# A change to a kernel

A Trainium2 kernel in Tile. Each change is traced through the code before it is run; then its result is given, and at the end why.

## The inputs

From the reference program:

~~~python
D_MODEL = 2048
BATCH = 1
SEQ = 512
DEPTH = 1
CTX_LEN = 256
GRID_W = 64
EPS = 1e-6
GLA_HEADS = 4
GLA_DK = 256
GLA_DV = 512
GLA_KEY = GLA_HEADS * GLA_DK
GLA_VAL = GLA_HEADS * GLA_DV
GLA_RANK = 16
GLA_GATE_NORM = 16.0
GLA_CHUNK = 64
RNN_WIDTH = D_MODEL
RNN_BLOCKS = 16
RNN_BLOCK_W = RNN_WIDTH // RNN_BLOCKS
CONV_W = 4
CONV_PAD = (2, 1)
LRU_C = 8.0
IN_SIZES = (GLA_KEY, GLA_KEY, GLA_VAL, GLA_VAL, GLA_RANK, GLA_RANK, RNN_WIDTH, RNN_WIDTH, D_MODEL, D_MODEL)
D_IN = sum(IN_SIZES)
kernel_name = "hybrid_gla_rglru_parallel_prefix_block"
_drawn_inputs = setup_inputs
def setup_inputs(seed: int = 0) -> dict:
    key = jax.random.key(seed)
    ks = jax.random.split(key, 24)
    f32 = jnp.float32
    nrm = lambda k, shape, fan_in: jax.random.normal(k, shape, f32) * fan_in ** -0.5
    x = jax.random.normal(ks[0], (BATCH, SEQ, D_MODEL), f32)
    c = jax.random.normal(ks[1], (BATCH, D_MODEL), f32)
    ctx = jax.random.normal(ks[2], (BATCH, CTX_LEN, D_MODEL), f32)
    c_ctx = jax.random.normal(ks[3], (D_MODEL,), f32)
    w_ada = nrm(ks[4], (DEPTH, D_MODEL, 3 * D_MODEL), D_MODEL) * 0.5
    b_ada = 0.02 * jax.random.normal(ks[5], (DEPTH, 3 * D_MODEL), f32)
    g_norm = 1.0 + 0.05 * jax.random.normal(ks[6], (DEPTH, D_MODEL), f32)
    w_in = nrm(ks[7], (DEPTH, D_MODEL, D_IN), D_MODEL)
    w_gla_a = nrm(ks[8], (DEPTH, 2, GLA_RANK, GLA_KEY), GLA_RANK)
    b_gla_a = 0.5 * jax.random.normal(ks[9], (DEPTH, 2, GLA_KEY), f32)
    g_gla_out = 1.0 + 0.05 * jax.random.normal(ks[10], (DEPTH, GLA_DV), f32)
    w_conv = nrm(ks[11], (DEPTH, CONV_W, RNN_WIDTH), CONV_W)
    b_conv = 0.02 * jax.random.normal(ks[12], (DEPTH, RNN_WIDTH), f32)
    w_rg_a = nrm(ks[13], (DEPTH, 2, RNN_BLOCKS, RNN_BLOCK_W, RNN_BLOCK_W), RNN_BLOCK_W)
    b_rg_a = 0.1 * jax.random.normal(ks[14], (DEPTH, 2, RNN_WIDTH), f32)
    w_rg_x = nrm(ks[15], (DEPTH, 2, RNN_BLOCKS, RNN_BLOCK_W, RNN_BLOCK_W), RNN_BLOCK_W)
    b_rg_x = 0.1 * jax.random.normal(ks[16], (DEPTH, 2, RNN_WIDTH), f32)
    u = jax.random.uniform(ks[17], (DEPTH, 2, RNN_WIDTH), f32, minval=0.9, maxval=0.999)
    a0 = u ** (1.0 / LRU_C)
    lam = jnp.log(a0) - jnp.log1p(-a0)
    w_o_gla = nrm(ks[18], (DEPTH, GLA_VAL, D_MODEL), GLA_VAL)
    w_o_rnn = nrm(ks[19], (DEPTH, RNN_WIDTH, D_MODEL), RNN_WIDTH)
    b_merge = 0.1 * jax.random.normal(ks[20], (DEPTH, 2 * D_MODEL), f32)
    w_out = nrm(ks[21], (DEPTH, D_MODEL, D_MODEL), D_MODEL)
    g_final = 1.0 + 0.05 * jax.random.normal(ks[22], (D_MODEL,), f32)
    return {"x": x, "c": c, "ctx": ctx, "c_ctx": c_ctx, "w_ada": w_ada, "b_ada": b_ada, "g_norm": g_norm,
            "w_in": w_in, "w_gla_a": w_gla_a, "b_gla_a": b_gla_a, "g_gla_out": g_gla_out, "w_conv": w_conv,
            "b_conv": b_conv, "w_rg_a": w_rg_a, "b_rg_a": b_rg_a, "w_rg_x": w_rg_x, "b_rg_x": b_rg_x, "lam": lam,
            "w_o_gla": w_o_gla, "w_o_rnn": w_o_rnn, "b_merge": b_merge, "w_out": w_out, "g_final": g_final}
def setup_inputs(seed=0):
    import zlib
    import numpy as np
    out = dict(_drawn_inputs(seed))
    spreads = {}
    factors = {'g_norm': 2.753,
     'g_gla_out': 8.0,
     'b_rg_a': 8.0,
     'b_rg_x': 6.343,
     'b_merge': 4.399,
     'b_conv': 2.809}
    for name, (base, spread) in spreads.items():
        noise = np.random.default_rng([zlib.crc32(name.encode()), seed]).standard_normal(out[name].shape)
        drawn = base * np.exp(spread * noise) if base else spread * noise
        out[name] = __import__('jax').numpy.asarray(drawn.astype(out[name].dtype))
    for name, factor in factors.items():
        out[name] = (out[name] * factor).astype(out[name].dtype)
    return out
~~~

## The kernel

This version passes the check below. Parts that the changes do not touch are left out, as marked.

~~~python
import concourse.bass as bass
import concourse.tile as tile
from concourse import mybir
from concourse.masks import make_identity
F32 = mybir.dt.float32
F32R = mybir.dt.float32r
AF = mybir.ActivationFunctionType
ALU = mybir.AluOpType
PSUM = bass.MemoryType.PSUM
DRAM = bass.MemoryType.DRAM
P = 128
D = 2048
KT = 16
TX = 512
TC = 256
TA = TX + TC
EPS = 1e-6
WAIT = "wait"
PC_C, PC_CC, PC_SH, PC_SC, PC_GN = 0, 16, 32, 48, 64
PC_BA, PC_GO, PC_WC, PC_BC = 80, 96, 100, 164
PC_BRA, PC_BRX, PC_LAM, PC_BM = 180, 212, 244, 276
NPAR = 308
W_K = 0
W_V = 16
W_R = 48
W_GR = 80
W_Q = 112
W_G = 128
W_M8 = 160
W_M9 = 192
W_OR = 224
W_OG = 256
W_OUT = 288
N_W = 320
START_BLOCKS = [[0], [1], [2], [3]] + [[k, k + 1] for k in range(4, KT, 2)]
VALUES_AT = [(), (("w", 0),), (), (("w", 1),), (), (("n", 4),), (), (("w", 3), ("n", 5))]
class Piece:
    def __init__(self, src, mm=None, post=None, conv=None, pre=None, n=1024):
        self.src, self.mm, self.post, self.conv, self.pre, self.n = src, mm, post, conv, pre, n
        self.hi = self.lo = self.raw = self.raws = self.before = None
class Kern:
    def __init__(self, tc, a, out):
        self.tc, self.nc, self.a, self.out = tc, tc.nc, a, out
        self.side = []
        self.pend = ()
        self.T = {"pe": 0.0, "dve": 0.0, "act": 0.0}
        self.rdy = {}
        self.table = None
        self.lim, self.slack = 4.0, 1.0
        self.conv_done = self.gr_done = self.q_done = self.heads_done = 0
    @staticmethod
    def _n(ap):
        n = 1
        for s in ap.shape[1:]:
            n *= s
        return n
    def _op(self, eng, cost, out, *ins):
        t = max([self.T[eng]] + [self.rdy.get(i.name, 0.0) for i in ins if not isinstance(i, (float, int))])
        self.T[eng] = t + cost
        self.rdy[out.name] = t + cost + 0.1
    TABLE = {AF.Sigmoid: "sig", AF.Exp: "exp", AF.Tanh: "exp", AF.Sqrt: "sqrt", AF.Ln: "ln"}
    def act(self, out, in_, func=AF.Copy, **kw):
        t = self.TABLE.get(func, self.table)
        sw = 1.3 if t != self.table else 0.0
        self.table = t
        self._op("act", self._n(in_) / 1200.0 + 0.2 + sw, out, in_)
        if "accum_out" in kw:
            self.rdy[kw["accum_out"].name] = self.T["act"] + 0.1
        return self.nc.scalar.activation(out=out, in_=in_, func=func, **kw)
    def tt(self, out, in0, in1, op):
        self._op("dve", self._n(out) / 960.0 + 0.08, out, in0, in1)
        return self.nc.vector.tensor_tensor(out=out, in0=in0, in1=in1, op=op)
    def ts(self, out, in0, s1, s2=None, op0=ALU.mult, op1=None):
        self._op("dve", self._n(out) / 960.0 + 0.08, out, in0, s1)
        if op1 is None:
            return self.nc.vector.tensor_scalar(out=out, in0=in0, scalar1=s1, scalar2=None, op0=op0)
        return self.nc.vector.tensor_scalar(out=out, in0=in0, scalar1=s1, scalar2=s2, op0=op0, op1=op1)
    def stt(self, out, in0, s, in1, op0, op1):
        self._op("dve", self._n(out) / 960.0 + 0.08, out, in0, in1)
        return self.nc.vector.scalar_tensor_tensor(out=out, in0=in0, scalar=s, in1=in1, op0=op0, op1=op1)
    def scan(self, out, a, u, init):
        self._op("dve", self._n(out) / 480.0 + 0.08, out, a, u)
        return self.nc.vector.tensor_tensor_scan(
            out=out, data0=a, data1=u, initial=init, op0=ALU.mult, op1=ALU.add
        )
    def side_load(self, out, in_):
        self.rdy[out.name] = self.T["pe"] + 7.0
        self.nc.sync.dma_start(out=out, in_=in_)
    def dep(self, *tiles):
        return tuple(t.name for t in tiles)
    def hilo(self, hi, lo, src):
        self.act(hi, src)
        self.tt(lo, src, hi.bitcast(F32), ALU.subtract)
    def mm(self, out, lhsT, rhs, start, stop, share=1):
        n = self._n(rhs)
        self._op("pe", (n / 2400.0 + 0.003 if n >= 256 else 0.213) / share, out, lhsT, rhs)
        self.nc.tensor.matmul(out, lhsT=lhsT, rhs=rhs, start=start, stop=stop, skip_group_check=True)
    def mm3(self, out, w, x, start, stop):
        (wh, wl), (xh, xl) = w, x
        self.mm(out, wh, xh, start, False)
        self.mm(out, wh, xl, False, False)
        self.mm(out, wl, xh, False, stop)
    def rstd(self, out, ss, n, tmp):
        v, y = tmp[:, 0], tmp[:, 1]
        self.ts(v, ss, 1.0 / n, EPS, ALU.mult, ALU.add)
        self.act(y, v, AF.Sqrt)
        self.nc.vector.reciprocal(out=y, in_=y)
        self.tt(out, y, y, ALU.mult)
        self.tt(out, out, v, ALU.mult)
        self.ts(out, out, -0.5, 1.5, ALU.mult, ALU.add)
        self.tt(out, out, y, ALU.mult)
    def load(self, p):
        if p.pre:
            p.pre()
        raws = p.raws or self.raws
        p.raw = raws[self.nraw % len(raws)].tile([P, 1024], F32, tag="raw", name="raw")
        self.nraw += 1
        self.nc.sync.dma_start(out=p.raw[:, 0:p.n], in_=p.src)
    def do_split(self, p):
        if p.conv:
            p.conv(p.raw)
        else:
            p.hi = self.ring.tile([P, 1024], F32R, tag="whi", name="whi")
            p.lo = self.ring.tile([P, 1024], F32R, tag="wlo", name="wlo")
            self.hilo(p.hi[:, 0:p.n], p.lo[:, 0:p.n], p.raw[:, 0:p.n])
    def run_side(self, force=False):
        T = self.T
        while self.side:
            if not force:
                if max(T["dve"], T["act"]) - T["pe"] > self.lim:
                    return
                if any(self.rdy.get(n, 0.0) + self.slack > T["pe"] for n in self.pend):
                    return
            try:
# ... lines 135 to 145 left out
    def zipg(*gens):
        gens = list(gens)
        while gens:
            for g in list(gens):
                try:
                    yield next(g)
                except StopIteration:
                    gens.remove(g)
    def need(self, done):
        while not done():
            assert self.side
            self.run_side(True)
    def flush_side(self):
        while self.side:
            self.run_side(True)
    def prime(self, pieces):
        self.primed = len(pieces)
        for p in pieces:
            self.load(p)
        return lambda: [self.do_split(p) for p in pieces]
    def run(self, pieces):
        n = len(pieces)
        nl = ns = self.primed
        real = [i for i, p in enumerate(pieces) if p.mm]
        for j, i in enumerate(real):
            target = real[min(j + 2, len(real) - 1)] + 1
            if j + 2 >= len(real):
                target = n
            while ns < target:
                while nl < min(n, ns + 1):
                    self.load(pieces[nl])
                    nl += 1
                self.do_split(pieces[ns])
                ns += 1
            while nl < n and nl - ns < len(pieces[nl].raws or self.raws):
                self.load(pieces[nl])
                nl += 1
            p = pieces[i]
            if p.before:
                p.before()
# ... lines 186 to 190 left out
    def g_feat(self, w0, evac, ctx, pre=None):
        st = {}
        ps = []
        def mk(pi):
            def mm(hi, lo):
                if pi == 0:
                    st["x"] = [self.px.tile([P, 512], F32, tag="px", name="px") for _ in range(2)]
                    if ctx:
                        st["c"] = self.pc.tile([P, 2, 256], F32, tag="pc", name="pc")
                h = hi.rearrange("p (k c) -> p k c", c=256)
                l = lo.rearrange("p (k c) -> p k c", c=256)
                for seg in ((0, 1) if ctx else (0,)):
                    for kk in range(4):
# ... lines 204 to 206 left out
                        for ct in range(2):
# ... lines 208 to 210 left out
                            else:
                                self.mm3(st["c"][:, ct, :], w, (self.chi[:, k, :], self.clo[:, k, :]),
                                         k == 0 and ct == 0, k == KT - 1)
            return mm
        def post():
            for ct in range(2):
                evac(ct, st["x"][ct], st["c"][:, ct, :] if ctx else None)
# ... lines 218 to 220 left out
    def g_tok(self, w0, evac):
        st = {}
        ps = []
        def mk(pi):
            def mm(hi, lo):
                if pi == 0:
                    st["x"] = [self.px.tile([P, 2, 256], F32, tag="px", name="px") for _ in range(2)]
                    st["c"] = self.pc.tile([P, 2, 256], F32, tag="pc", name="pc")
                h = hi.rearrange("p (k c) -> p k c", c=256)
                l = lo.rearrange("p (k c) -> p k c", c=256)
                for seg in range(3):
                    for kk in range(4):
# ... lines 233 to 235 left out
                        for j in range(2):
# ... lines 237 to 240 left out
                            self.mm3(o[:, j, :], (xh[:, k, t0:t0 + P], xl[:, k, t0:t0 + P]),
                                     (h[:, kk, :], l[:, kk, :]), k == 0 and j == 0, k == KT - 1)
            return mm
        for pi in range(4):
            ps.append(Piece(self.a["w"][w0 + pi], mk(pi), (lambda: evac(st["c"], *st["x"])) if pi == 3 else None))
        return ps
    def g_head(self, w0, evac):
        st = {}
        ps = []
        def mk(pi):
            def mm(hi, lo):
                if pi == 0:
                    st["o"] = [self.px.tile([P, 512], F32, tag="px", name="px") for _ in range(4)] + \
                              [self.pc.tile([P, 512], F32, tag="pc", name="pc") for _ in range(2)]
# ... lines 255 to 269 left out
    def build(self):
        tc, nc, a = self.tc, self.nc, self.a
        pools = {}
        def open_pool(name, **kw):
            cm = tc.tile_pool(name=name, **kw)
            pools[name] = cm
            return cm.__enter__()
        def close_pool(name):
            pools.pop(name).__exit__(None, None, None)
# ... lines 279 to 281 left out
        raw = open_pool("raw", bufs=2)
# ... lines 283 to 286 left out
        self.pc = open_pool("pc", bufs=2, space=PSUM)
        self.ps = open_pool("ps", bufs=1, space=PSUM)
        self.kS = dram.tile([8, P, TA], F32, tag="kS", name="kS")
        self.vS = dram.tile([4, P, 6, 512], F32, tag="vS", name="vS")
        self.yS = dram.tile([8, P, 2, 512], F32, tag="yS", name="yS")
        self.oS = dram.tile([8, P, 2, 512], F32, tag="oS", name="oS")
        self.gS = dram.tile([32, P, 512], F32, tag="gS", name="gS")
        self.rS = dram.tile([1, D], F32, tag="rS", name="rS")
        self.par = const.tile([P, NPAR], F32, name="par")
        self.ident = const.tile([P, P], F32, name="ident")
        self.ones = const.tile([P, 1], F32, name="ones")
        self.cp = const.tile([P, 32], F32, name="cp")
# ... lines 299 to 302 left out
        self.xhi = xp.tile([P, KT, TX], F32R, tag="xhi", name="xhi")
        self.xlo = xp.tile([P, KT, TX], F32R, tag="xlo", name="xlo")
        cpool = open_pool("cx", bufs=1)
        self.chi = cpool.tile([P, KT, TC], F32R, tag="chi", name="chi")
        self.clo = cpool.tile([P, KT, TC], F32R, tag="clo", name="clo")
# ... lines 308 to 311 left out
        def to_rnn():
# ... lines 313 to 315 left out
            self.mask = late.tile([P, 384], F32, name="mask")
            self.lax = late.tile([P, TA], F32R, name="lax")
# ... lines 318 to 321 left out
            self.gacc = rp.tile([P, 1024], F32, tag="gacc", name="gacc")
            for n, w, d, m in (("wh", 512, F32R, 1), ("wl", 512, F32R, 1), ("wr", 512, F32, 1), ("gr", TX, F32, 3),
                               ("sgr", TX, F32, 2), ("stg", 512, F32, 2), ("grow", 512, F32, 1), ("xr", TA, F32, 3),
                               ("xh", TA, F32R, 1), ("xc", TA, F32, 1), ("xl", TA, F32R, 1)):
                rp.tile([P, w], d, tag=n, name=n + "0", bufs=m)
# ... lines 327 to 329 left out
        for j in range(8):
            main += self.g_feat(W_R + 4 * j, self.evac_r(j), True)
            main += self.g_feat(W_GR + 4 * j, self.evac_gr(j), False)
            for kind, i in VALUES_AT[j]:
                if kind == "w":
                    main += self.g_head(W_V + 8 * i, self.evac_head(i))
                else:
                    main += self.g_tok(W_V + 4 * i, self.evac_v(i))
        gp = self.gate_pieces()
        mixed = []
        for i, p in enumerate(main):
            mixed.append(p)
            if i >= 20 and i % 2 == 0 and gp:
                mixed.append(gp.pop(0))
        first = pcs + mixed + gp
        def to_gla():
            self.flush_side()
            close_pool("rnn")
            close_pool("cx")
            self.st = open_pool("st", bufs=3)
            self.gl = open_pool("gla", bufs=1)
            self.side.append(self.gla_all())
            self.lim, self.slack = 3.0, 1.5
# ... lines 353 to 363 left out
        R = {}
        def swap():
            self.flush_side()
            close_pool("gla")
            self.yp = yp = open_pool("yp", bufs=1)
            R["y"] = [yp.tile([P, KT, 512], F32R, tag=t, name=t) for t in ("yhi", "ylo")]
            self.m1 = yp.tile([P, KT, 512], F32, tag="m1", name="m1")
        def swap_x():
            R["o"] = [xp.tile([P, KT, 512], F32R, tag=t, name=n) for t, n in (("xhi", "ohi"), ("xlo", "olo"))]
        def swap_m():
            self.mhi, self.mlo = [self.yp.tile([P, KT, 512], F32R, tag=t, name=n)
                                  for t, n in (("yhi", "mhi"), ("ylo", "mlo"))]
        def conv(r, i):
            def f(raw):
                hi, lo = R[r]
                self.hilo(hi[:, 2 * i:2 * i + 2, :].rearrange("p a t -> p (a t)"),
                          lo[:, 2 * i:2 * i + 2, :].rearrange("p a t -> p (a t)"), raw)
            return f
        def flat(t, i):
            return t[i].rearrange("p a t -> p (a t)")
        cy = [Piece(flat(self.yS, i), conv=conv("y", i), pre=swap if i == 0 else None) for i in range(8)]
        co = [Piece(flat(self.oS, i), conv=conv("o", i), pre=swap_x if i == 0 else None) for i in range(8)]
        n = len(main) - 8
        for i in range(8):
            main.insert(n + 2 * i + 1, cy[i])
# ... lines 389 to 407 left out
    def start(self, sp, raw0, raw, prime):
        nc, a, T = self.nc, self.a, self.T
        par = self.par
        INF = 1e9
        SW = 0.18
        LAG = 0.5
        def at(eng, cost, *deps):
            T[eng] = max(T[eng], *deps) + cost if deps else T[eng] + cost
            return T[eng] + 0.08
        dma = [2.0]
        def fetch(out, src, eng=nc.sync, dep=0.0):
            eng.dma_start(out=out, in_=src)
            n = self._n(out)
            dma[0] = max(dma[0], dep) + n * 0.00125
            return dma[0] + 1.9
        sgm = sp.tile([P, 2, 16], F32, name="sgm")
        self.cs = self.sm.tile([P, 2, 16], F32, name="cs", bufs=1)
        S = sp.tile([P, KT, 32], F32, name="S")
# ... lines 426 to 431 left out
        sc1 = sp.tile([P, 16], F32, name="sc1")
# ... lines 433 to 435 left out
        AB = sp.tile([P, KT, 2, 2], F32, name="AB")
        tok = [sp.tile([P, 1024], F32, name=f"tok{i}") for i in range(12)]
        width = TX, TC
        rms = [sp.tile([P, n], F32, name=f"rms{n}") for n in width]
        ones = sp.tile([P, P], F32, name="ones")
# ... lines 441 to 443 left out
        hot = []
        rk = {}
        last = [None]
        def pe(kind, cost, *deps):
            sw = SW if last[0] != kind and "pa" in (kind, last[0]) else 0.0
            last[0] = kind
            return at("pe", cost + sw, *deps)
        def poll():
            n = 0
            while n < len(todo):
                if todo[n][0]() <= T["pe"]:
                    todo.pop(n)[1]()
# ... lines 456 to 458 left out
            while max(T["dve"], T["act"]) <= T["pe"] + LAG:
                ok = [i for i in idle if i[0]() <= T["pe"]]
                if not ok:
                    break
                idle.remove(ok[0])
                ok[0][1]()
            loads()
        tok_ok = [INF] * 2
        px_done = [0] * 8
        sb_free = [0.0]
        pr0 = self.px.tile([P, 4, 2], F32, tag="px", name="pr")
        half = []
        def load_tok(i, d):
            t = fetch(tok[i], a["xT"][i] if i < 8 else a["ctxT"][i - 8], dep=d)
            (idle if i >= 8 else todo).append((lambda: t, lambda: squares(i, t)))
        def squares(i, t):
            if i < 8:
                q = self.ring.tile([P, 1024], F32R, tag="whi", name="sq").bitcast(F32)
                nc.scalar.activation(out=q, in_=tok[i], func=AF.Square)
                e = at("act", 1.06, t)
                if i % 2 == 0:
                    half.append(self.ring.tile([P, 1024], F32R, tag="wlo", name="sh").bitcast(F32)[:, 0:512])
# ... lines 481 to 490 left out
            for j in range(2):
                x = tok[i][:, j * 512:j * 512 + 512]
                if i == 8 and j == 0:
                    nc.scalar.activation(out=acc, in_=x, func=AF.Square)
                    f = at("act", 0.63, t)
# ... lines 496 to 504 left out
        def sums(i, h, r):
            for j in range(4):
                nc.tensor.matmul(pr0[:, j, :], lhsT=h[:, j * P:(j + 1) * P], rhs=ones[:, 0:2],
                                 start=i == 1 and j == 0, stop=i == 7, skip_group_check=True)
            t = pe("pr", 1.87, r)
            if i == 7:
                rstd(0, pr0, t)
        def sums_c(r):
            pr = self.ps.tile([P, 2, 2], F32, tag="sb", name="pr")
            for j in range(2):
                nc.tensor.matmul(pr[:, j, :], lhsT=rms[1][:, j * P:(j + 1) * P], rhs=ones[:, 0:2], start=True, stop=True)
            rstd(1, pr, pe("pr", 0.45, r, sb_free[0]))
        def rstd(s, pr, t):
            n = width[s] // P
            q = sp.tile([P, 4], F32, tag="rq", name="rq")[:, 0:n]
            self.rstd(q, pr[:, :, 0], D, sp.tile([P, 2, 4], F32, tag="rt", name="rt")[:, :, 0:n])
# ... lines 521 to 525 left out
            g = sp.tile([P, 512], F32, tag="hf", name="diag", bufs=2)
# ... lines 527 to 531 left out
        def spread(s, g, r):
            w = width[s]
            pool, tag = (self.ps, "sb") if s else (self.px, "px")
            pr = pool.tile([P, w], F32, tag=tag, name="pr")
            nc.tensor.matmul(pr, lhsT=ones, rhs=g[:, 0:w], start=True, stop=True)
            t = pe("pr", w / 600 + 0.05, r)
            nc.scalar.activation(out=rms[s], in_=pr, func=AF.Copy)
            tok_ok[s] = at("act", w / 1200 + 0.18, t + 0.4)
            if s:
                sb_free[0] = tok_ok[s]
        blocks = START_BLOCKS
        pieces = [(b, i) for b, ks in enumerate(blocks) for i in range(4 * len(ks))]
        slots = [(0.0, raw0.tile([P, 1024], F32, name=f"araw{i}")) for i in range(4)] + [(0.0, t) for t in tok[8:12]]
        araw = {}
        nada, nload = [0], [0]
        order = [("tok", i) for i in range(8)]
        for n in range(len(pieces)):
            order.append(("ada", n))
            if n in (3, 7):
# ... lines 551 to 553 left out
        def loads():
            while nload[0] < len(order):
                kind, n = order[nload[0]]
                if kind == "ada":
                    f = [s for s in slots if n < 24 or all(s[1] is not t for t in tok[8:12])]
                    if not f:
                        return
                    slots.remove(f[0])
                    d, t = f[0]
                    araw[n] = t, fetch(t, a["wss"][n], dep=d)
                elif kind == "tok":
                    d = 0.0
                    if n >= 8:
                        f = [s for s in slots if s[1] is tok[n]]
                        if not f or px_done[0] < 2:
                            return
                        slots.remove(f[0])
# ... lines 571 to 576 left out
        def ada_ready():
            n = nada[0]
            if n >= len(pieces):
                return INF
            b, i = pieces[n]
            w = n + len(blocks[b]) - 1
            if w not in araw:
                return INF
            return max(araw[w][1], pa_free[0] if i == 0 else 0.0)
        def ada():
            b = pieces[nada[0]][0]
            m = len(blocks[b])
            w = 256 * m
            kn = 1024 // w
            for _ in range(m):
                n = nada[0]
                i = pieces[n][1]
                raw_, r = araw.pop(n)
                if i == 0:
                    self.pa = self.ps.tile([P, w], F32, tag="sa", name="pa")
                for kk in range(kn):
                    k = kn * i + kk
                    q = k % 4
                    nc.tensor.matmul(self.pa[32 * q:32 * q + 32], lhsT=S[:, k, :], rhs=raw_[:, kk * w:(kk + 1) * w],
                                     start=k < 4, stop=k >= KT - 4, skip_group_check=True)
                slots.append((pe("pa", 0.45, r, pa_free[0] if i == 0 else 0.0), raw_))
                nada[0] += 1
            if i == 4 * m - 1:
                row = sp.tile([P, 512], F32, tag="hf", name="row", bufs=2)
                nc.scalar.activation(out=row[:, 0:w], in_=self.pa, func=AF.Copy)
                r = pa_free[0] = at("act", w / 1200 + 0.18, T["pe"] + 0.3)
                hot.append((lambda: max(r, sb_free[0]), lambda: mod(b, row, r)))
        def mod(b, row, r):
            m = len(blocks[b])
            pm = self.ps.tile([P, 2 * m, 4, 32], F32, tag="sb", name="pm")
            for j in range(2 * m):
                nc.tensor.transpose(pm[:, j, :, :].rearrange("p q c -> p (q c)"), row[:, j * P:(j + 1) * P], self.ident)
            t = pe("pm", 0.22 * m, r, sb_free[0])
            ms = sp.tile([P, 4, 4, 2], F32, tag="ms", name="ms")
            m4 = sp.tile([P, 4, 2, 2], F32, tag="m4", name="m4")
            m2 = sp.tile([P, 4, 2], F32, tag="m2", name="m2")
# ... lines 618 to 631 left out
        def modulate(k, s, r):
# ... lines 633 to 641 left out
            nc.vector.scalar_tensor_tensor(out=lo[:, k, :], in0=x, scalar=b, in1=hi[:, k, :].bitcast(F32), op0=ALU.add,
                                           op1=ALU.subtract)
            rk[k, s] = t = at("dve", w / 960 + 0.22, t)
            if s == 0:
                px_done[k // 2] += 1
                if px_done[k // 2] == 2 and k > 1:
                    slots.append((t, tok[k // 2]))
        LX = [("x", i) for i in range(6)]
        LC = [("c", i) for i in range(4)]
        fifo = []
        for k in range(KT - 2):
            fifo += [(0, (k,), LX[i:i + 2]) for i in (0, 2, 4)]
        fifo += [(0, (KT - 2, KT - 1), [u]) for u in LX]
        X6, X7 = ("x", 6), ("x", 7)
        for k in range(KT - 2):
            fifo += [(1, (k,), u) for u in (LC[0:2], LC[2:4], [X6, X7])]
        fifo += [(1, (KT - 2, KT - 1), [u]) for u in [X6] + LC + [X7]]
        left = {}
        for c, ks, us in fifo:
            for k in ks:
                left[c, k] = left.get((c, k), 0) + 1
        wk, bank = {}, {}
        kraw = {}
# ... lines 665 to 668 left out
        def load_key(eng):
            n = nkload[0]
            if n < 2 * KT:
                w = cols[n // KT]
                t = raw.tile([P, 1024], F32, tag="raw", name="kraw")
                kraw[n] = t, fetch(t[:, 0:w], a["w"][W_K + n % KT][:, 0:w], eng, kfree[n % 2])
                nkload[0] += 1
                ksplit_soon()
        def ksplit_soon():
            n = nksplit[0]
            if n in kraw and gone[0] >= n - 2:
                r = kraw[n][1]
                todo.append((lambda: r - 0.3, lambda: ksplit(n)))
                nksplit[0] += 1
        def ksplit(n):
            t, r = kraw.pop(n)
            hi = self.ring.tile([P, 1024], F32R, tag="whi", name="khi")
            lo = self.ring.tile([P, 1024], F32R, tag="wlo", name="klo")
# ... lines 687 to 696 left out
        def place(u):
            s, i = u
            if s == "x":
                return ("px", i) if i < 4 else ("pc", i % 2)
            return "px", i
        nst = [0]
        def evac(u):
            s, i = u
            dst = tok[1 + nst[0] // 2][:, nst[0] % 2 * 512:nst[0] % 2 * 512 + 512]
            nst[0] += 1
            nc.scalar.activation(out=dst, in_=bank.pop(u), func=AF.Copy, scale=0.0625)
            bfree[place(u)] = at("act", 0.62)
            if s == "x":
                nc.sync.dma_start(out=self.kS[i][:, TC:TA], in_=dst)
            else:
                for j in range(2):
                    nc.sync.dma_start(out=self.kS[2 * i + j][:, 0:TC], in_=dst[:, j * 256:j * 256 + 256])
        def key_ready():
            if not fifo:
                return INF
            c, ks, us = fifo[0]
            t = 0.0
            for k in ks:
                t = max(t, wk[c, k][2] if (c, k) in wk else INF)
                for s, i in us:
                    t = max(t, rk.get((k, 0 if s == "x" else 1), INF))
            if c and ks[0] == 0:
                t = max([t] + [bfree.get(place(u), INF) for u in us])
            return t
        def key():
            r = key_ready()
            c, ks, us = fifo.pop(0)
            for u in us:
                s, i = u
                if ks[0] == 0:
                    bfree.pop(place(u), None)
                    pool = place(u)[0]
                    bank[u] = (self.px if pool == "px" else self.pc).tile([P, 512], F32, tag=pool, name="k" + s)
                for k in ks:
                    hi, lo, _ = wk[c, k]
                    for e in range(1 if s == "x" else 2):
# ... lines 738 to 742 left out
                        for m, (l, x) in enumerate(((hi, xh), (hi, xl), (lo, xh))):
                            nc.tensor.matmul(o, lhsT=l[:, w], rhs=x[:, k, :], start=k == 0 and m == 0 and e == 0,
                                             stop=k == KT - 1 and m == 2, skip_group_check=True)
                    r = pe("k", 0.69 if s == "x" else 0.71, r)
                if ks[-1] == KT - 1:
# ... lines 748 to 756 left out
        while nada[0] < len(pieces) or hot or fifo:
            poll()
            cand = []
            now = T["pe"]
            if hot:
                cand.append((hot[0][0](), 0))
            kr = key_ready()
            cand.append((kr, 2))
            landed = sum(r <= now for _, r in araw.values())
            if not (fifo and kr <= now and last[0] != "pa" and landed < min(3, len(pieces) - nada[0])):
                cand.append((ada_ready(), 1))
            t0 = max(now, min(c[0] for c in cand))
            pend = [t[0]() for t in todo] + [max(t[0](), T["dve"] - LAG, T["act"] - LAG) for t in idle]
            if t0 > now and pend and min(pend) < t0 and min(pend) > now:
                T["pe"] = min(pend)
                continue
            assert t0 < INF, (now, cand, pend, len(fifo))
            which = min((p for r, p in cand if r <= t0))
            if which == 0:
                hot.pop(0)[1]()
            elif which == 1:
                ada()
            else:
                key()
            if primed is None and nksplit[0] == 2 * KT and not kraw:
                primed = prime()
            if primed and len(fifo) <= 3:
                primed()
                primed = False
        for t in todo + idle:
            t[1]()
    def la_pieces(self):
        st = {}
        ps = []
        for pi in range(2):
            def conv(raw, pi=pi):
                st[pi] = self.ring.tile([P, 1024], F32R, tag="whi", name="wla")
                self.act(st[pi], raw)
                h = st[pi].rearrange("p (k c) -> p k c", c=P)[:, :, 96:P]
                self.tt(h, raw.rearrange("p (k c) -> p k c", c=P)[:, :, 96:P], h.bitcast(F32), ALU.subtract)
            def mm(hi, lo, pi=pi):
                if pi == 0:
                    st["x"] = self.px.tile([P, 512], F32, tag="px", name="px")
                    st["c"] = self.pc.tile([P, 256], F32, tag="pc", name="pc")
                h = st[pi].rearrange("p (k c) -> p k c", c=P)
                for kk in range(8):
                    k = pi * 8 + kk
                    for o, xh, xl in ((st["x"], self.xhi, self.xlo), (st["c"], self.chi, self.clo)):
                        self.mm(o, h[:, kk, :], xh[:, k, :], k == 0, False)
                        self.mm(o[0:96], h[:, kk, 0:96], xl[:, k, :], False, k == KT - 1)
                    yield
            def post():
                for dst, src in ((self.lax[:, 0:TC], st["c"]), (self.lax[:, TC:TA], st["x"])):
                    self.act(dst, src)
                    self.tt(dst[64:96], src[64:96], dst[64:96].bitcast(F32), ALU.subtract)
            ps.append(Piece(self.a["wla"][pi], mm, post if pi == 1 else None, conv=conv))
        return ps
    def evac_v(self, j):
        def f(c, x0, x1):
            h, o = j // 2, (j % 2) * 256
            for i, t in enumerate((c, x0, x1)):
                s = self.rp.tile([P, 512], F32, tag="stg", name="vt", bufs=2).rearrange("p (a c) -> p a c", a=2)
                self.act(s, t)
                self.nc.gpsimd.dma_start(out=self.vS[h, :, 2 * i:2 * i + 2, o:o + 256], in_=s)
        return f
    def evac_head(self, h):
        def f(t, x):
            s = self.rp.tile([P, 512], F32, tag="stg", name="vt", bufs=2)
            self.act(s, x)
            self.nc.gpsimd.dma_start(out=self.vS[h, :, (t + 2) % 6, :], in_=s)
        return f
    def evac_r(self, j):
        def f(ct, x, c):
            self.need(lambda: self.conv_done >= 2 * j + ct - 2)
            xr = self.rp.tile([P, TA], F32, tag="xr", name="xr", bufs=3)
            self.act(xr[:, 0:TC], c)
            self.act(xr[:, TC:TA], x)
            self.xr[2 * j + ct] = xr
        self.xr = getattr(self, "xr", {})
        return f
    def evac_gr(self, j):
        self.gr = getattr(self, "gr", {})
        def f(ct, x, c):
            self.need(lambda: self.gr_done >= 2 * j + ct - 2)
            g = self.rp.tile([P, TX], F32, tag="gr", name="gr", bufs=3)
            self.act(g, x)
            self.gr[2 * j + ct] = g
            self.side.append(self.rnn_block(2 * j + ct))
        return f
    def decay_consts(self):
        lam = self.par[:, PC_LAM:PC_LAM + 32]
        e, z, z2, w = (self.rp.tile([P, 32], F32, name=f"cp{i}") for i in range(4))
# ... lines 849 to 866 left out
    def rnn_block(self, b):
        nc, rp, par = self.nc, self.rp, self.par
        xr, gr = self.xr.pop(b), self.gr.pop(b)
        wr = rp.tile([P, 512], F32, tag="wr", name="wr")
        wh = rp.tile([P, 512], F32R, tag="wh", name="wh")
        wl = rp.tile([P, 512], F32R, tag="wl", name="wl")
        self.side_load(wr, self.a["wrg"][b])
        xc = rp.tile([P, TA], F32, tag="xc", name="xc")
# ... lines 875 to 877 left out
        for j, s in ((0, -2), (1, -1), (3, 1)):
            for lo, hi in ((0, TC), (TC, TA)):
                d0, d1 = max(lo, lo - s), min(hi, hi - s)
                self.stt(xc[:, d0:d1], xr[:, d0 + s:d1 + s], t(j), xc[:, d0:d1], ALU.mult, ALU.add)
            yield 0
        self.conv_done = b + 1
        xh = rp.tile([P, TA], F32R, tag="xh", name="xh")
        xl = rp.tile([P, TA], F32R, tag="xl", name="xl")
# ... lines 886 to 889 left out
        for m in range(4):
            yield self.dep(xl, wl, *g)
            px = self.ps.tile([P, 512], F32, tag="sa", name="rx")
            pcx = self.ps.tile([P, 256], F32, tag="sb", name="rc")
# ... lines 894 to 896 left out
            o = rp.tile([P, TA], F32, tag=f"g{m}", name=f"g{m}")
# ... lines 898 to 903 left out
        sgr = rp.tile([P, TX], F32, tag="sgr", name="sgr", bufs=2)
# ... lines 905 to 909 left out
        for d in range(2):
            r = g[2 * d]
            c = self.cp[:, 16 * d + b:16 * d + b + 1]
            av = rp.tile([P, TA], F32, tag=f"a{d}", name=f"a{d}")
# ... lines 914 to 917 left out
            sq = rp.tile([P, TA], F32, tag="sq", name="sq")
# ... lines 919 to 943 left out
                def conv(raw, hf=hf, k=k):
                    s, acc = self.cs[:, 0, k:k + 1], self.gacc
                    if k == 0:
                        self.ts(acc, raw, s)
                    else:
                        self.stt(acc, raw, s, acc, ALU.mult, ALU.add)
                    if k == KT - 1:
                        self.side.insert(0, self.gate_row(acc, hf))
                out.append(Piece(self.a["wgt"][hf, k], conv=conv))
        return out
    def gate_row(self, acc, hf):
        nc = self.nc
        for j in range(2):
            row = self.rp.tile([P, 512], F32, tag="grow", name="grow")[0:1]
            yield self.dep(acc)
            pr = self.pc.tile([P, 512], F32, tag="pc", name="pr")[0:1]
            nc.tensor.matmul(pr, lhsT=self.ones, rhs=acc[:, j * 512:(j + 1) * 512], start=True, stop=True)
            self.act(row, pr)
            c0 = hf * 1024 + j * 512
            nc.gpsimd.dma_start(out=self.rS[:, c0:c0 + 512], in_=row)
            yield self.dep(row)
    def evac_q(self, h):
        self.qt = getattr(self, "qt", {})
        def f(ct, x, c):
            if ct == 0:
                self.need(lambda: self.q_done >= h)
                self.qn = self.gl.tile([P, 2, TX], F32, tag="q", name="q")
            self.act(self.qn[:, ct, :], x)
            if ct == 1:
                self.qt[h] = self.qn
        return f
    def evac_g(self, h, j):
        self.sg = getattr(self, "sg", {})
        def f(ct, x, c):
            if j == 0 and ct == 0:
                self.need(lambda: self.heads_done >= h)
                self.sg[h] = self.gl.tile([P, 4, TX], F32, tag="sgg", name="sgg")
            e = 2 * j + ct
            s = self.sg[h][:, e, :]
            self.act(s, x, AF.Sigmoid)
            self.stt(s, x, self.par[:, PC_GO + e:PC_GO + e + 1], s, ALU.mult, ALU.mult)
        return f
    def evac_m(self, t):
        def f(ct, x, c):
            s = self.st.tile([P, 512], F32, tag="st", name="mst")
            self.act(s, x, AF.Sigmoid, bias=self.par[:, PC_BM + t + ct:PC_BM + t + ct + 1])
            self.nc.gpsimd.dma_start(out=self.gS[t + ct], in_=s)
        return f
    def gla_all(self):
        self.qt = {}
        yield from self.gla_decay(0)
        for h in range(4):
            while h not in self.qt:
                yield WAIT
            yield from self.gla_scores(h)
            yield from self.gla_out(h)
    def gla_z(self, h):
        nc, gl, par = self.nc, self.gl, self.par
        self.k = gl.tile([P, 2, TA], F32, tag="k", name="k")
        self.side_load(self.k, self.kS[2 * h:2 * h + 2].rearrange("a p t -> p a t"))
        up = self.up
        self.Z = Z = gl.tile([P, 4, TA], F32, tag="Z", name="Z")
        for dd in range(4):
            d, dt = dd // 2, dd % 2
            yield self.dep(up, Z)
            pz = self.ps.tile([P, 512], F32, tag="sa", name="pz")
            pzc = self.ps.tile([P, 256], F32, tag="sb", name="pzc")
# ... lines 1011 to 1016 left out
    def gla_log(self, h):
        gl, Z = self.gl, self.Z
        Zf = Z.rearrange("p a t -> p (a t)")
        T = [gl.tile([P, 1024], F32, tag="s", name="lt", bufs=3) for _ in range(3)]
# ... lines 1021 to 1024 left out
        for i in range(3):
            self.act(T[i], T[i], AF.Ln, bias=1.0)
            z = Zf[:, i * 1024:(i + 1) * 1024]
            self.stt(z, z, 0.0, T[i], ALU.min, ALU.subtract)
            yield 0
        for dd in range(4):
# ... lines 1031 to 1036 left out
    def gla_up(self, h):
        nc, gl = self.nc, self.gl
        upr = gl.tile([P, 512], F32, tag="s", name="upr", bufs=3)
        self.side_load(upr, self.a["wup"][h])
        self.up = gl.tile([P, 512], F32R, tag="up", name="up")
        yield self.dep(upr)
        self.act(self.up, upr)
        self.tt(self.up[32:64], upr[32:64], self.up[32:64].bitcast(F32), ALU.subtract)
        yield 0
    def gla_decay(self, h):
        yield from self.gla_up(h)
        yield from self.gla_z(h)
        yield from self.gla_log(h)
    def gla_scores(self, h):
        nc, gl = self.nc, self.gl
        q, k, Z = self.qt[h], self.k, self.Z
        Ah = gl.tile([P, 6, TX], F32R, tag="Ah", name="Ah")
        Al = gl.tile([P, 6, TX], F32R, tag="Al", name="Al")
        self.A = Ah, Al
        pcs = [self.pc.tile([P, 512], F32, tag="pc", name="pcs") for _ in range(2)]
        s_t = lambda: gl.tile([P, 2, TX], F32, tag="s", name="st", bufs=3)
        h_t = lambda: gl.tile([P, 2, TX], F32R, tag="h", name="ht", bufs=7)
        b4 = lambda t: t.rearrange("p a (c t) -> p a c t", t=P)
        cpv = lambda o, i: nc.vector.tensor_copy(out=o, in_=i)
        S = {}
        def views(d):
            cz = Z[:, 2 * d:2 * d + 2, :]
            return b4(cz), cz[:, :, TC:TA], (P - 1 if d == 0 else 0)
        def make_ctx(d):
            c4, cx, last = views(d)
            Bt = c4[:, :, :, last]
            eB = self.sm.tile([P, 2, 6], F32, tag="eB", name="eB")
            self.act(eB, Bt, AF.Exp, scale=0.0625)
            q1 = s_t()
            self.act(q1, cx, AF.Exp, scale=0.0625)
            pre, fa, fb, bl = (self.sm.tile([P, 2, n], F32, tag=t, name=t)
# ... lines 1073 to 1075 left out
            X = lambda i: eB[:, :, 2 + i:3 + i]
# ... lines 1077 to 1131 left out
        def mm_ctx(d):
            q3h, q3l, kch = S["ctx"]
            for s in range(2):
                for dt in range(2):
                    w = (kch[:, dt, s * P:(s + 1) * P], kch[:, dt, TC + s * P:TC + (s + 1) * P])
                    self.mm3(pcs[s], w, (q3h[:, dt, :], q3l[:, dt, :]), d == 0 and dt == 0, d == 1 and dt == 1)
        def make_k(d):
            c4, cx, last = views(d)
            k1 = s_t()
            self.tt(b4(k1), c4[:, :, 2:6, last:last + 1].to_broadcast([P, 2, 4, P]), b4(cx), ALU.subtract)
            self.act(k1, k1, AF.Exp, scale=0.0625)
            yield 0
            self.tt(k1, k1, k[:, :, TC:TA], ALU.mult)
            k1h, k1l = h_t(), h_t()
            self.act(k1h, k1)
            yield 0
            self.tt(k1l, k1, k1h.bitcast(F32), ALU.subtract)
            S["k"] = k1h, k1l
        def make_qd(d):
            c4, cx, last = views(d)
            G = s_t()
            self.tt(b4(G), b4(cx), b4(cx)[:, :, :, 63:64].to_broadcast([P, 2, 4, P]), ALU.subtract)
# ... lines 1154 to 1167 left out
        def mm_blk(d):
            k1h, k1l = S["k"]
            qah, qal, qb = S["q"]
            pa = self.ps.tile([P, 512], F32, tag="sa", name="pa_")
            pb = self.ps.tile([P, 512], F32, tag="sb", name="pb_")
            ka, kb, kl = (0, 1, 2) if d == 0 else (3, 2, 1)
            kw = lambda dt, j: (k1h[:, dt, j * P:(j + 1) * P], k1l[:, dt, j * P:(j + 1) * P])
            for dt in range(2):
                self.mm3(pa[:, 0:384], kw(dt, ka), (qah[:, dt, 0:384], qal[:, dt, 0:384]), dt == 0, dt == 1)
            for dt in range(2):
                self.mm3(pb[:, 0:256], kw(dt, kb), (qb[:, dt, 0:256], qb[:, dt, 256:512]), dt == 0, dt == 1)
            for dt in range(2):
                self.mm3(pb[:, 256:512], kw(dt, kl), (qah[:, dt, 256:512], qal[:, dt, 256:512]), False, dt == 1)
            if d == 0:
                dst = ((2, 128, 512, pa[:, 0:384]), (3, 256, 512, pb[:, 0:256]), (4, 384, 512, pb[:, 384:512]))
            else:
                dst = ((5, 0, 384, pa[:, 0:384]), (4, 0, 256, pb[:, 0:256]), (3, 0, 128, pb[:, 384:512]))
            for j, t0, t1, src in dst:
                self.hilo(Ah[:, j, t0:t1], Al[:, j, t0:t1], src)
        def make_kd(d):
            G = S["qd"][2]
            kdh, kdl = h_t(), h_t()
            self.hilo(kdh, kdl, G)
            S["kd"] = kdh, kdl
        def mm_diag(d):
            qdh, qdl, _ = S["qd"]
            kdh, kdl = S["kd"]
            pd = [self.ps.tile([P, 2, 256], F32, tag=t, name="pd") for t in ("sa", "sb")]
# ... lines 1196 to 1200 left out
            m = gl.tile([P, 4, P], F32, tag="dg", name="dg") if d == 0 else \
# ... lines 1202 to 1230 left out
        def load_v(i):
            vr.append(s_t())
            self.side_load(vr[i], self.vS[h, :, 2 * i:2 * i + 2, :])
# ... lines 1234 to 1237 left out
        def conv_v(i):
            yield self.dep(vr[i])
            a_, b_ = h_t(), h_t()
            self.hilo(a_, b_, vr[i])
            v.append((a_, b_))
# ... lines 1243 to 1261 left out
    def gla_out(self, h):
# ... lines 1263 to 1266 left out
        po = [self.pc.tile([P, 512], F32, tag="pc", name="po"), self.pc.tile([P, 512], F32, tag="pc", name="po"),
              self.ps.tile([P, 512], F32, tag="sa", name="po"), self.ps.tile([P, 512], F32, tag="sb", name="po")]
        ss = self.sm.tile([P, 4], F32, tag="oss", name="oss")
        rs = self.sm.tile([P, 4], F32, tag="ors", name="ors")
        tmp = self.sm.tile([P, 2, 4], F32, tag="otmp", name="otmp")
# ... lines 1272 to 1281 left out
        on = {}
        def norm(t):
            on[t] = self.st.tile([P, 512], F32, tag="st", name="on")
            self.ts(on[t], po[t], rs[:, t:t + 1])
        norm(0)
        yield 0
        for t in range(4):
# ... lines 1289 to 1292 left out
            pt = (self.pc if t < 2 else self.ps).tile([P, 4, P], F32, tag=("pc", "pc", "sa", "sb")[t], name="pt")
# ... lines 1294 to 1305 left out
    def g_out(self, w0, R, r, evac):
        st = {}
        ps = []
        for pi in range(4):
            def mm(hi, lo, pi=pi):
                if pi == 0:
                    st["x"] = [self.px.tile([P, 512], F32, tag="px", name="px") for _ in range(2)]
# ... lines 1313 to 1322 left out
            def post():
                for ct in range(2):
                    evac(ct, st["x"][ct])
            ps.append(Piece(self.a["w"][w0 + pi], mm, post if pi == 3 else None))
        return ps
    def evac_or(self, j):
        def f(ct, x):
            t = 2 * j + ct
            s = self.st.tile([P, 512], F32, tag="st", name="gst")
            self.nc.gpsimd.dma_start(out=s, in_=self.gS[16 + t])
            self.tt(self.m1[:, t, :], x, s, ALU.mult)
        return f
    def evac_og(self, j):
        def f(ct, x):
            t = 2 * j + ct
            s = self.st.tile([P, 512], F32, tag="st", name="gst")
            self.nc.gpsimd.dma_start(out=s, in_=self.gS[t])
            self.tt(s, x, s, ALU.mult)
            m = self.m1[:, t, :]
            self.tt(m, m, s, ALU.add)
            self.hilo(self.mhi[:, t, :], self.mlo[:, t, :], m)
        return f
    def g_final(self, j):
# ... lines 1346 to 1348 left out
        def setup():
            self.xres = self.xp.tile([P, 4, D], F32, tag="xhi", name="xres")
            gv = self.xp.tile([P, 4, D], F32, tag="xlo", name="gv")
            self.gt, self.gf = gv[:, 0, :], gv[:, 1, :]
            self.junk = gv[:, 2, 0:512]
            gb = gv[:, 3, :]
            self.gb = gb
            self.fss = self.sm.tile([P, 4, 4], F32, tag="fss", name="fss")
        def loads(pi):
            if pi < 4:
                nc.sync.dma_start(out=self.xres[:, pi, :], in_=a["x"][pi * P:(pi + 1) * P, :])
            if pi == 0:
                nc.sync.dma_start(out=self.gt, in_=self.rS.partition_broadcast(P))
            elif pi == 1:
                nc.sync.dma_start(out=self.gb, in_=a["bgt"].partition_broadcast(P))
            elif pi == 4:
                nc.sync.dma_start(out=self.gf, in_=a["gfin"].partition_broadcast(P))
        def mm_k(t, pi, hi, lo):
            for kk in range(2):
                k = 2 * pi + kk
                self.mm3(st["o"][t], (self.mhi[:, k, t * P:(t + 1) * P], self.mlo[:, k, t * P:(t + 1) * P]),
                         (hi[:, kk * 512:(kk + 1) * 512], lo[:, kk * 512:(kk + 1) * 512]), k == 0, k == KT - 1)
        def evac(t, then=None):
            c0 = j * 512
            xr = self.xres[:, t, c0:c0 + 512]
            y = self.st.tile([P, 512], F32, tag="st", name="yt")
            self.tt(y, st["o"][t], self.gt[:, c0:c0 + 512], ALU.mult)
            self.tt(xr, xr, y, ALU.add)
            if then:
                then()
            if j == 3:
                self.act(self.junk, xr, AF.Square, accum_out=self.fss[:, t, j:j + 1])
        def squares():
# ... lines 1382 to 1387 left out
            if j == 2:
                f = self.fss
                self.fsum = self.sm.tile([P, 4], F32, tag="fsum", name="fsum")
# ... lines 1391 to 1393 left out
        held = []
        for pi in range(8):
            def mm(hi, lo, pi=pi):
                if pi == 0:
                    if j == 0:
                        setup()
                    if j % 2 == 1:
                        st["o"] = [self.px.tile([P, 512], F32, tag="px", name="px") for _ in range(4)]
                    else:
                        st["o"] = [self.pc.tile([P, 512], F32, tag="pc", name="px") for _ in range(2)] + \
                                  [self.ps.tile([P, 512], F32, tag=t, name="px") for t in ("sa", "sb")]
# ... lines 1405 to 1422 left out
            def post():
                if j < 3:
                    for t in range(4):
                        evac(t)
                    self.side.append(squares())
            ps.append(Piece(a["w"][W_OUT + 8 * j + pi], mm, post if pi == 7 else None))
        return ps
    def finish(self, t):
        nc = self.nc
        rs = self.sm.tile([P, 1], F32, tag="frs", name="frs")
        v = self.sm.tile([P, 1], F32, tag="fv", name="fv")
        y = self.sm.tile([P, 1], F32, tag="fy", name="fy")
# ... lines 1435 to 1446 left out
            def rest():
                self.ts(x[:, 1280:D], x[:, 1280:D], rs)
                nc.sync.dma_start(out=o[:, 1280:D], in_=x[:, 1280:D])
# ... lines 1450 to 1456 left out
def pack(i):
# ... lines 1458 to 1460 left out
    def g256(w):
        n = w.shape[1] // 256
        return w.reshape(4, 4, P, n, 256).transpose(3, 0, 2, 1, 4).reshape(n * 4, P, 1024)
    def g512(w):
        n = w.shape[1] // 512
        return w.reshape(8, 2, P, n, 512).transpose(3, 0, 2, 1, 4).reshape(n * 8, P, 1024)
# ... lines 1467 to 1480 left out
    la = np.tile(c(6144, 6176), (1, 4))
# ... lines 1482 to 1489 left out
    def col(v):
        return np.asarray(v).reshape(-1, P).T
# ... lines 1492 to 1504 left out
def build(nc, shapes):
    args = {n: nc.dram_tensor(f"in_{n}", s, F32, kind="ExternalInput").ap() for n, s in shapes.items()}
    out = nc.dram_tensor("out_0", (TX, D), F32, kind="ExternalOutput").ap()
    with tile.TileContext(nc) as tc:
        with tc.manual_schedule():
            Kern(tc, args, out).build()
def kernel(**inputs):
    import concourse.bacc as bacc
    from concourse.bass_utils import run_bass_kernel_spmd
    arrays = pack(inputs)
    nc = bacc.Bacc("TRN2", target_bir_lowering=False, num_devices=1)
    build(nc, {n: v.shape for n, v in arrays.items()})
    r = run_bass_kernel_spmd(nc, [{f"in_{n}": v for n, v in arrays.items()}], core_ids=[0])
    return r.results[0]["out_0"].reshape(1, TX, D)
~~~

## The check

Each version is built for the chip and then run in the instruction-level simulator with its race detector on. The run must end, and the outputs must be finite and agree with the reference within bounds. A version can fail by a data race, a semaphore race, a deadlock, NaN or inf, wrong values, a read of memory that it has not written, or a refusal by the build. The simulator fills memory that was never written with NaN and refuses most reads of bytes that still belong to an earlier tile. Tile gives a tile its slot at its first write; tiles of one tag take their slots in the order in which the code first writes them, while other ready work may be reordered; a deadlock over slots is found when the kernel is built.

## Change 1, to the kernel above

~~~diff
--- before.py
+++ after.py
@@ -33,7 +33,7 @@
 W_OUT = 288
 N_W = 320
 START_BLOCKS = [[0], [1], [2], [3]] + [[k, k + 1] for k in range(4, KT, 2)]
-VALUES_AT = [(), (("w", 0),), (), (("w", 1),), (), (("n", 4),), (), (("w", 3), ("n", 5))]
+VALUES_AT = [(), (("w", 0),), (), (), (("w", 1),), (), (("n", 4),), (("w", 3), ("n", 5))]
 class Piece:
     def __init__(self, src, mm=None, post=None, conv=None, pre=None, n=1024):
         self.src, self.mm, self.post, self.conv, self.pre, self.n = src, mm, post, conv, pre, n
@@ -339,7 +339,7 @@
         mixed = []
         for i, p in enumerate(main):
             mixed.append(p)
-            if i >= 20 and i % 2 == 0 and gp:
+            if i >= 32 and i % 2 == 0 and gp:
                 mixed.append(gp.pop(0))
         first = pcs + mixed + gp
         def to_gla():
@@ -762,8 +762,8 @@
                 cand.append((hot[0][0](), 0))
             kr = key_ready()
             cand.append((kr, 2))
-            landed = sum(r <= now for _, r in araw.values())
-            if not (fifo and kr <= now and last[0] != "pa" and landed < min(3, len(pieces) - nada[0])):
+            if not (fifo and kr <= now and last[0] != "pa" and fifo[0][2][0] != ("x", 0)
+                    and rk.get((fifo[0][1][-1] + 1, 0), INF) <= now):
                 cand.append((ada_ready(), 1))
             t0 = max(now, min(c[0] for c in cand))
             pend = [t[0]() for t in todo] + [max(t[0](), T["dve"] - LAG, T["act"] - LAG) for t in idle]
~~~

### Trace

1. Diff, in order.
 - `VALUES_AT`: head 1 (`g_head`, 8 pieces, 4 `px` + 2 `pc` banks) moves from after j=3 to after j=4. Value block 4 (`g_tok`, 4 pieces, 2 `px` + 1 `pc`) moves from j=5 to j=6.
 - `i >= 32`: the gate pieces (tag `raw`, `gacc`, then `pc` and `grow`) start 12 main pieces later.
 - `start`: the rule that withholds `ada()` now looks at `fifo` and `rk`, not at `landed`. It changes the interleaving on `sa`, `sb`, `px`, `pc` and the `slots`.

2. Is each value column still written once? Heads: w0, w1, w3. Blocks n4 and n5 write head 2, since `j // 2` is 2 with offsets 0 and 256. All of `vS` is covered, and j=7 still ends the list with w3 and n5.

3. Do the gate pieces still fit? The appended loop adds 8·8 = 64 pieces, plus 24 for heads and 8 for blocks: 96. Even i from 32 to 94 gives 32 places, and `wgt[hf, k]` has 2·16 = 32. The last goes after i=94. Anything left would follow through `+ gp`. Any earlier content of `main` is left out and would only add places.

4. Could the last `conv` run after `close_pool("rnn")`? The hook of `to_gla` is left out. The last printed mm of `first` (block n5) reads `self.chi`, and its post uses `self.rp`, so `to_gla` has to come after that piece in any version. The last gate piece precedes it, and `run` splits it before i=93's mm. `flush_side()` then finishes the row.

5. Does `gate_row` meet a full `pc`? A head holds both banks into its last piece, and a PE wait for a third would sit before the matmuls that free them. Taking the loop as starting at index 0, heads are at 16–23, 48–55 and 84–91. Gate 15 follows i=62 and is split before i=61's mm; the next head is 22 pieces away. Gate 31 is split before i=93, after head 3's last piece. Block n5 holds one `pc` tile, leaving one for `pr`, and the two `pr` tiles are evacuated in turn. That closes the cycle better than before, where gate 31 came after i=82, just ahead of head 3.

6. Does `gacc` survive until both halves are read? `gate_row(acc, 0)` is generated through `run_side`, while gate 16 does `self.ts(acc, raw, s)` on the same tile. A late read in code order would see the new half. Gate 16 is split before i=63's mm, so the window is the mms of 61 and 62. They are `gr` pieces without ctx: 24 matmuls of 0.216, about 5.2 us each, 10.4 us together. Formerly the window was 49 and 50, `r` pieces with ctx, about 15.6 us.

7. How much is needed? `side.insert(0, …)` puts the row in front, but `lim` of 4.0 and `slack` of 1.0 still gate it. With DVE 4 us ahead plus the accumulate (about 1.2 us), acc is due near 5.2 us and passes at about 6.2. The row adds an ACT copy of 0.63 and another slack, about 1.8 us: near 8.0 of 10.4. An overshooting side step could eat the rest. `run_side` and the start of `gate_pieces` are partly left out, so neither a miss nor a guard is established; this remains a possible F.

8. Are xr and gr slots safe with the moved heads? `need(lambda: self.conv_done >= 2*j+ct-2)` and its `gr` twin force the side work before a fourth tile of three. These counts follow j, not the position of values. `stg` has two buffers, each read by a DMA issued right after its write, and tile tracking orders reuse.

9. New condition in `start`: can it index wrongly or starve? `fifo` is tested first. `fifo[0][2][0]` is the tuple of the first unit. `fifo[0][1][-1] + 1` reaches 16 at the end; `rk.get` gives INF and `ada` becomes a candidate. When `ada` is withheld, `kr <= now`, so `t0 < INF` holds and `key()` pops one entry. At ("x", 0) of each k `ada` is allowed, so progress continues.

10. Does more or less `ada` break banks? `pa` of the next block waits on `pa_free`, set after its ACT copy has been written in code. `mod` stays priority 0, before a third `row` of the two `hf` buffers. Key banks at k=0 still need `rk`, which follows `tok_ok`, hence after `pr` was read. Raw slots return only after their matmuls are issued.

11. Weighing: pool use, coverage and the start loop close. The riskiest new access is the second read of `gacc` in `gate_row` against gate 16's overwrite, which the `side.insert(0, …)` line and the estimated margin close narrowly. The forecast is a pass, with wrong values as the main alternative.

Verdict before the run: it passes the check (chance of passing: 71 in 100).

### Result

The version passed the check. It also gave the right result on a Trainium2 chip.

## Why change 1 passed

A near version deadlocked:

~~~text
DeadlockException: Deadlock detected!
Tile pr_4839 (needed by I-4840, InstMatmult from kernel.py::960) is waiting for a slot of tag 'pc' of pool 'pc' (bufs=2); all of that tag's slots are held by pc_4742, pc_4743.
Tile raw_4863 (needed by I-4864, InstDMACopy from kernel.py::118) is waiting for a slot of tag 'raw' (without tag= or offset=, a tile's tag is its name) of pool 'raw' (bufs=2); all of that tag's slots are held by raw_4801, raw_4803.
If the tiles on a line above must be live at the same time, raise bufs= for their tag or give some of them another tag.
  line 1516, in kernel: build(nc, {n: v.shape for n, v in arrays.items()})
  line 1508, in build: with tile.TileContext(nc) as tc:
~~~

From that version to this one:

~~~diff
--- before.py
+++ after.py
@@ -340,5 +340,5 @@
         for i, p in enumerate(main):
             mixed.append(p)
-            if i >= 20 and i % 2 == 0 and gp:
+            if i >= 32 and i % 2 == 0 and gp:
                 mixed.append(gp.pop(0))
         first = pcs + mixed + gp
~~~

The fragile place is tag `pc`, two slots. `g_head` takes both at its first piece and keeps them into its last piece, while `gate_row` takes another for `pr` and issues a matmul on the same PE queue.

Counting `main` from 0 (its start is left out), the change puts head 1 at pieces 48–55. With `i >= 20`, gate 15 follows i=50; `run` splits it before piece 49's matmuls, and `self.side.insert(0, self.gate_row(acc, hf))` then offers the row while head 1 holds both banks. The matmul for `pr` stands ahead of the head matmuls that must finish before a slot is freed. The message shows this: `pr_4839` waits for tag `pc`, held by `pc_4742` and `pc_4743`, likely head 1's pair. The wait of `raw_4863` likely follows, since splitting and loading stall behind it.

`if i >= 32` moves gate 15 to after i=62, past head 1 and 22 pieces before head 3 at 84–91. Gate 31 moves to after i=94, past head 3's last piece; block n5 holds only one `pc` tile, leaving one for `pr`. In the earlier kernel head 1 stood at 40–47, so gate 15 after i=50 was already clear. The deciding rule, that all slots of a tag held makes the next tile wait, comes from the message; the piece order comes from the code.

The trace in hindsight. Step 5 decided it: it names the PE wait for a third `pc` bank and places gates 15 and 31 clear of the heads. Recounted, 96 pieces, 32 gate places, the 22-piece gap, and the 10.4 and 15.6 us windows hold. Step 11 ranks the `gacc` overwrite above the `pc` cycle, though the near run broke at the latter. The piece numbers of steps 3 to 6 rest on `main` starting empty, though step 3 rightly notes that earlier content would only add places; step 4 on a left-out hook; step 7 on estimated engine lead and unseen lines of `run_side` and `gate_pieces`. The pass and the correct chip result settle the `gacc` doubt for this schedule, not its margin.

To carry over. When pieces are moved in an interleaved list, recount where each side job starts against every piece that holds all slots of the PSUM tag it needs, including how far ahead `run` splits.
